# A change to a kernel

A Trainium2 kernel in raw Bass. Each change is traced through the code before it is run; then its result is given, and at the end why.

## The inputs

From the reference program:

~~~python
D_MODEL = 1024
BATCH = 1
SEQ = 256
DEPTH = 2
HEAD_DIM = 64
ROPE_THETA = 10000.0
EPS = 1e-6
Q_BLOCK = 128
A_HEADS = 4
MOBA_BLOCK = 256
MOBA_TOPK = 3
B_HEADS = 8
B_KV_HEADS = 2
WINDOW = 128
C_HEADS = 4
C_HALF = HEAD_DIM // 2
N_BRANCH = 3
D_FF = 2816
CONV_W = 3
A_W = A_HEADS * HEAD_DIM
B_QW = B_HEADS * HEAD_DIM
B_KVW = B_KV_HEADS * HEAD_DIM
C_W = C_HEADS * HEAD_DIM
IN_SIZES = (A_W, A_W, A_W, B_QW, B_KVW, B_KVW, C_W, C_W, C_W, N_BRANCH * D_MODEL)
IN_COLS = sum(IN_SIZES)
SPLIT_POINTS = tuple(np.cumsum(IN_SIZES)[:-1].tolist())
RWKV_HEADS = 8
RWKV_HEAD_DIM = 64
RWKV_WIDTH = RWKV_HEADS * RWKV_HEAD_DIM
DECAY_LORA = 64
AAA_LORA = 64
GATE_LORA = 128
RWKV_GN_EPS = 64e-5
RWKV_COLS = 3 * RWKV_WIDTH + DECAY_LORA + AAA_LORA + GATE_LORA
CONF_WIDTH = 256
CONF_CONV_WIDTH = 31
CONF_COLS = 2 * CONF_WIDTH
SHORT_WIDTH = 256
SHORT_CONV_WIDTH = 3
SHORT_COLS = 3 * SHORT_WIDTH
N_BRANCHES = 3
GATE_COLS = N_BRANCHES * D_MODEL
N_EXPERTS = 8
TOP_K = 2
def setup_inputs(seed=0):
    out = dict(first_inputs(seed))
    for name, value in second_inputs(seed + 1).items():
        if name != "x":
            out[name + "_2"] = value
    return out
def setup_inputs(seed=0):
    import zlib
    import numpy as np
    out = dict(_drawn_inputs(seed))
    spreads = {}
    factors = {'qn_a': 7.883,
     'kn_a': 8.0,
     'qn_b': 8.0,
     'kn_b': 8.0,
     'sinks': 7.046,
     'qn_c': 3.396,
     'kn_c': 3.256,
     'subln': 3.274,
     'conv_b': 4.725,
     'rwkv_w2_2': 8.0,
     'rwkv_a0_2': 5.546,
     'rwkv_k_k_2': 43.535,
     'rwkv_k_a_2': 7.489,
     'rwkv_ln_g_2': 30.483,
     'rwkv_ln_b_2': 29.517,
     'conf_dw_b_2': 5.206,
     'conf_ln_g_2': 21.696,
     'conf_ln_b_2': 23.408}
    for name, (base, spread) in spreads.items():
        noise = np.random.default_rng([zlib.crc32(name.encode()), seed]).standard_normal(out[name].shape)
        drawn = base * np.exp(spread * noise) if base else spread * noise
        out[name] = __import__('jax').numpy.asarray(drawn.astype(out[name].dtype))
    for name, factor in factors.items():
        out[name] = (out[name] * factor).astype(out[name].dtype)
    return out
~~~

## The kernel

This version passes the check below. Parts that the changes do not touch are left out, as marked.

~~~python
from contextlib import ExitStack
import numpy as np
import concourse.bass as bass
from concourse import mybir
F32 = mybir.dt.float32
F32R = mybir.dt.float32r
ALU = mybir.AluOpType
ACT = mybir.ActivationFunctionType
AX = mybir.AxisListType
P = 128
SEQ = 256
TB = SEQ // P
D = 1024
KT = D // P
DEPTH = 2
FF = 2816
FJ = FF // 256
N_EXP = 8
MORE = 3
UNIT = 2048
HD = 64
# ... lines 22 to 36 left out
FFN = 3 * FJ
MIX2_0 = DEPTH * LAYER1
FFN_0 = MIX2_0 + MIX2
MIX2_1 = FFN_0 + FFN
MOE_0 = MIX2_1 + MIX2
N_UNITS = MOE_0 + N_EXP * FFN
# ... lines 43 to 48 stand in the diff
    order = []
    for j in range(FJ):
# ... lines 51 to 66 left out
        self.at = [i % early if i < turnover else (i - turnover) % late for i in range(FFN)]
# ... lines 68 to 71 left out
    def last_user(self, i):
        b = self.at[i % FFN]
        return next(u for u in range(i - 1, i - 1 - FFN, -1) if self.at[u % FFN] == b)
# ... lines 75 to 84 left out
HOME = homes()
MOE_SLOT = Rotation(MOE_RING, MOE_RING_LATE, MOE_TURNOVER)
MOE_PART = Rotation(MOE_SPLIT, MOE_SPLIT_LATE, MOE_SPLIT_TURNOVER)
# ... lines 88 to 90 left out
        self.at, self.size = {}, 0
    def add(self, name, width):
        self.at[name] = (self.size, width)
# ... lines 94 to 112 left out
PAR = param_names()
# ... lines 114 to 116 left out
        self.sem, self.known, self.where = sem, known, where
        self.now, self.steps, self.kind, self.start = 0, {}, "once", 0
    def done(self, *key):
        key = self._named(key)
        self.now += 1
        self.steps[key] = (self.kind, self.now - self.start)
        return self.sem, 1
    def _value(self, kind, n, lag=0):
        if kind == "once":
            return n
        base, per = self.known.get("base", 1), self.known.get("per", 1)
# ... lines 128 to 132 left out
    def of(self, *key):
        last = self._named(key)
        key = last if last in self.steps or last in self.known else key
        return self.sem, self._value(*(self.steps.get(key) or self.known.get(key, ("once", 1))))
    def before(self, *key):
        return self.sem, self._value(*self.known.get(key, ("turn", 1)), lag=1)
    def last(self):
        return self.sem, self._value(self.kind, self.now - self.start)
    def same(self, key, as_key):
        self.steps[self._named(key)] = self.steps[self._named(as_key)]
    def enter(self):
        self.kind, self.start = "turn", self.now
# ... lines 145 to 149 left out
        self.kind, self.start = "after", self.now
        self.where["turn"], self.where["last"] = self.where["turns"], True
def emit(nc, known, stream, par_d, cst_d, rows_d, x_d, out_d, n_stages):
    turn_rows_d = nc.dram_tensor("turn_rows", (SEQ, D), F32).ap()
    slot_rows_d = nc.dram_tensor("slot_rows", (N_EXP - 1 + MORE + 1, P, D), F32).ap()
    ctx = ExitStack()
    with ctx:
        def sb(name, width):
            return ctx.enter_context(nc.sbuf_tensor(name, [P, -(-width // 8) * 8], F32))[:, 0:width]
        where = {"turn": None, "turns": None, "last": False}
        def steps(name):
            return Steps(ctx.enter_context(nc.semaphore(name)), known.get(name, {}), where)
# ... lines 162 to 167 stand in the diff
        group_rows = sb("group_rows", 2 * 512)
        xres = sb("xres", TB * D)
# ... lines 170 to 177 left out
        Z = sb("Z", 21504)
        z_at = nc.sbuf_base - 4 * 21504
        def rounded(name, at, width, base=None):
            return nc.alloc_sbuf_tensor_at(name, [P, width], F32R, offset=(z_at if base is None else base) + 4 * at)[:, :]
# ... lines 182 to 233 left out
        banks = [ctx.enter_context(nc.psum_tensor(f"bank{i}", [P, 512], F32))[:, :] for i in range(8)]
# ... lines 235 to 237 left out
        def ct(name, i=0, n=None):
            a, w = CST.at[name]
            return cst[:, a + i:a + (w if n is None else i + n)]
        small_at = {}
        def sm(name, width):
            if name not in small_at:
                used = sum(w for _, w in small_at.values())
                assert used + width <= 512
                small_at[name] = (used, width)
            a, w = small_at[name]
            return small[:, a:a + w]
        s_swapped = [ctx.enter_context(nc.semaphore(f"halves_swapped{b}")) for b in range(2)]
        T = steps("matmul_done")
        A = steps("scalar_done")
# ... lines 252 to 257 stand in the diff
        s_x = [ctx.enter_context(nc.semaphore(f"x{tb}_loaded")) for tb in range(TB)]
        s_norm_rows = ctx.enter_context(nc.semaphore("norm_rows_loaded"))
        s_group_rows = ctx.enter_context(nc.semaphore("group_rows_loaded"))
# ... lines 261 to 279 left out
        def moe_slot(i):
            b = MOE_SLOT.at[i]
            return home(b) if b < RING else (yT, xT)[b - RING]
# ... lines 283 to 300 left out
        def ffn_tile(kind, j):
# ... lines 302 to 307 stand in the diff
        for h in range(4):
# ... lines 309 to 414 left out
        xr = xres.rearrange("p (b n) -> p b n", b=TB)
# ... lines 416 to 423 left out
        y_hi, y_lo = rounded("y_hi", 1024, D, gates_at), rounded("y_lo", 1024 + D, D, gates_at)
        pick = gates[:, 3072:3328].rearrange("p (b n) -> p b n", b=TB)
        pickw = gates[:, 3328:3584].rearrange("p (b n) -> p b n", b=TB)
        pickT = rounded("pickT", 3584, TB * P, gates_at)
        pickw_sum = gates[:, 3840:4096]
# ... lines 429 to 431 left out
        def slot_table(name):
            a, w = slot_tables[name]
            return sm("gsum", 16)[:, 0:w] if name == "slot_share" else gates[:, 5120 + a:5120 + a + w]
        slot_rows = [[gates[:, 5120:5120 + D], Z[:, 12288:12288 + D]], [gates[:, a:a + D] for a in (1024, 1024 + D)]]
        xe_hi, xe_lo = (rounded(n, a, KT * P).rearrange("p (k n) -> p k n", k=KT)
                        for n, a in (("xe_hi", 13440), ("xe_lo", 14464)))
        hT_hi, hT_lo = (rounded(n, a, 512).rearrange("p (b n) -> p b n", b=2) for n, a in (("hT_hi", 15488), ("hT_lo", 16000)))
# ... lines 439 to 445 stand in the diff
        conf = Z[:, 3584:4608].rearrange("p (t n) -> p t n", n=SEQ)
# ... lines 447 to 461 left out
        stmp = Z[:, 20992:21504]
# ... lines 463 to 476 left out
        def grow(v, shape, axis):
            return v.unsqueeze(axis).broadcast_to(shape)
# ... lines 479 to 482 left out
        def _(sp):
# ... lines 484 to 519 left out
            if n_stages == 4:
                def load(i, expert):
                    sp.dma_start(moe_slot(i), stream[expert * FFN + (MOE_0 + i)]).then_inc(s_moe_slot[MOE_SLOT.at[i]], 16)
# ... lines 523 to 527 left out
                def turn(n, peeled, expert, next_expert=None):
# ... lines 529 to 535 stand in the diff
                        else:
                            sp.wait_ge(*V.before("moe_lo", user % FFN))
# ... lines 538 to 562 stand in the diff
            if n_stages >= 3:
                sp.wait_ge(*G.of("final"))
            sp.wait_ge(s_out, 32)
        @block.tensor
        def _(pe):
# ... lines 568 to 575 left out
                    t = nc.tensor.transpose(turn_bank(k)[:, at:at + P], src[:, tb, k * P:(k + 1) * P], ct("ident"))
# ... lines 577 to 747 left out
                                r = nc.tensor.transpose(banks[7][:, at], wide_norms[:, at], ct("ident"))
# ... lines 749 to 752 left out
                            r = nc.tensor.transpose(banks[3][:, tb * P:(tb + 1) * P], vb_rows[:, tb * P:(tb + 1) * P], ct("ident"))
# ... lines 754 to 1078 left out
            if n_stages == 4:
                mixer(1, MIX2_1)
                sel = sm("tables", 6 * 24).rearrange("p (t c) -> p t c", t=6)[:, 0:2, :]
# ... lines 1082 to 1087 left out
                for k in range(KT):
                    for tb in range(TB):
                        r = mm(banks[2 + k // 4][:, (k % 4) * P:(k % 4 + 1) * P], xr[:, tb, k * P:(k + 1) * P],
                               pick[:, tb, :], start=(tb == 0), stop=(tb == TB - 1))
                    if k % 4 == 3:
# ... lines 1093 to 1101 stand in the diff
                        i = MOE_UNIT[(kind, j)]
                        if i >= 2:
                            pe.wait_ge(*V.of("moe_lo", i))
                        else:
                            pe.wait_ge(*(V.of("first_lo", i) if peeled else V.before("moe_lo", i)))
                        for q in range(4):
                            k = q + 4 * (kind == "far")
# ... lines 1109 to 1116 stand in the diff
                            pe.wait_ge(*V.of("hT", j - 1))
                        for c in range(2):
# ... lines 1119 to 1130 stand in the diff
                        for c, half in order:
# ... lines 1132 to 1141 left out
                    for j in range(FJ):
                        if j == 0:
                            pe.wait_ge(*(V.of("xe0", 0) if peeled else V.before("xe", 0)))
                        elif j >= 2:
                            pe.wait_ge(*V.of("moe_hidden", j - 2))
                        up("near", j)
# ... lines 1148 to 1162 stand in the diff
                                r = mm(banks[7][:, 256:257], pick[:, tb, :], ct("token", tb, 1), start=(tb == 0), stop=(tb == TB - 1))
# ... lines 1164 to 1169 stand in the diff
                            if k % 4 == 3:
# ... lines 1171 to 1188 left out
        def _(sc):
# ... lines 1190 to 1611 left out
            if n_stages == 4:
# ... lines 1613 to 1625 left out
                def turn(n, peeled, last=False):
                    where["turn"] = n
                    order = moe_order()
                    def hT(j):
                        sc.wait_ge(*T.of("turned_hidden", j))
                        if j >= 2:
                            sc.wait_ge(*T.of("moe_down", j - 2))
# ... lines 1633 to 1638 stand in the diff
                            act_(y_rows[:, half:half + 1], ct("ones", 0, 1), ACT.Copy).then_inc(*A.done("y", half))
                        else:
                            sc.wait_ge(*T.before("moe_down", FJ - 1))
                            act_(y_rows[:, at], banks[half], ACT.Copy).then_inc(*A.done("y", half))
                    for i in range(2, FFN + 2):
                        at = i % FFN
                        if i < FFN or not last:
                            sc.wait_ge(*(moe_loaded(i, n) if i < FFN else moe_loaded(i - FFN, n + 1)))
                            user = MOE_PART.last_user(i)
# ... lines 1648 to 1653 left out
                        if kind == "far":
                            sc.wait_ge(*T.of("moe_far", j))
                            if j >= 2:
                                sc.wait_ge(*V.of("moe_hidden", j - 2))
# ... lines 1658 to 1676 stand in the diff
                load_turns(sc)
                with sc.Fori(1, where["turns"]) as n:
                    turn(n, False)
# ... lines 1680 to 1685 stand in the diff
                for tb in range(TB):
                    layer_norm_sum("ln2", 1, tb)
        @block.vector
        def _(ve):
            where["last"] = False
            v = nc.vector
            def own():
                ve.wait_ge(*V.last())
# ... lines 1694 to 2173 left out
                v.tensor_tensor(flat(a_), flat(kk), flat(t2), ALU.mult).then_inc(*V.done("at", l))
# ... lines 2175 to 2300 left out
                        v.tensor_tensor(invs[0][:, hs, :], other, grow(ct("near"), [P, 4, 64], 1), ALU.mult)\
# ... lines 2302 to 2374 left out
                            v.tensor_tensor(stmp, flat(state), banks[3], ALU.add).then_inc(*V.done("stmp", l, c))
# ... lines 2376 to 2433 left out
            if n_stages == 4:
# ... lines 2435 to 2473 left out
                v.tensor_tensor(wgt[:, :, 0:8], wv, grow(sm("wsum", 2), [P, TB, 8], 2), ALU.mult)\
                    .then_inc(*V.done("weights"))
# ... lines 2476 to 2487 stand in the diff
                one_hot(pick, 0, "sel", "pick0")
                first_split(1)
                def xe_low(ready, key):
                    for i in range(2):
# ... lines 2492 to 2526 stand in the diff
                                           in1=y_hi[:, at].bitcast(F32), op0=ALU.mult, op1=ALU.subtract).then_inc(*key)
# ... lines 2528 to 2544 stand in the diff
                        ve.wait_ge(*L.last())
                        v.tensor_tensor(row, row, over, ALU.add).then_inc(*L.done("slot_row"))
# ... lines 2547 to 2564 left out
                def add_slot_rows(tb, step):
# ... lines 2566 to 2568 left out
                    if step == 0:
                        ve.wait_ge(*A.of("scaled_rows", tb))
                        v.scalar_tensor_tensor(out=first, in0=first, scalar=share[:, tb:tb + 1], in1=xr[:, tb, :],
                                               op0=ALU.mult, op1=ALU.add).then_inc(*L.done("slots_added", tb))
                    else:
# ... lines 2574 to 2582 stand in the diff
                            .then_inc(*V.done("hT", j))
                    for i in range(2, FFN + 2):
                        at = i % FFN
                        if i < FFN or not last:
                            ve.wait_ge(*A.of("moe_hi", at))
                            v.tensor_tensor(moe_part(w_lo, at), moe_slot(at), moe_part(w_hi, at).bitcast(F32), ALU.subtract)\
                                .then_inc(*V.done("moe_lo", at))
                        kind, j = order[i - 2]
                        if kind == "far":
                            ve.wait_ge(*A.of("moe_silu", j))
                            if j >= 2:
                                ve.wait_ge(*T.of("turned_hidden", j - 2))
                            elif not peeled:
# ... lines 2596 to 2616 stand in the diff
                            if not last:
                                xe_low("xe", "xe")
                            hT(FJ - 1)
# ... lines 2620 to 2623 left out
                with ve.Fori(1, where["turns"]) as n:
# ... lines 2625 to 2637 stand in the diff
                layer_norm("ln2", 1, "x2", lambda tb, half: T.of("last_scattered", tb, half), add_last, by_half=True)
            V.steps[("final",)] = (V.kind, V.now - V.start)
        @block.gpsimd
        def _(po):
            where["last"] = False
            g = nc.gpsimd
            def own():
                po.wait_ge(*G.last())
# ... lines 2646 to 2730 left out
            if n_stages == 4:
# ... lines 2732 to 2760 left out
                for tb in range(TB):
                    for k in range(2):
# ... lines 2763 to 2765 left out
                        g.indirect_dma_start(slot_rows[tb][k], None, slots_d, bass.IndirectOffsetOnAxis(ap=at, axis=0))\
# ... lines 2767 to 2773 stand in the diff
    i, j = np.meshgrid(np.arange(P), np.arange(P), indexing="ij")
    c["ident"] = (i == j).astype(f)
# ... lines 2776 to 2779 left out
        half = dim // 2
# ... lines 2781 to 2788 left out
    same = i // CHUNK == j // CHUNK
# ... lines 2790 to 2825 left out
    stream, par = np.empty((N_UNITS, P, UNIT), np.float32), {}
    at = [0]
# ... lines 2828 to 2832 left out
        for kind, j in ffn_order():
# ... lines 2834 to 2836 left out
        for kind, j in moe_order():
# ... lines 2838 to 2851 left out
        two = lambda n: np.tile(x[n][l], 2).reshape(P, 1)
# ... lines 2853 to 2881 left out
    rows = np.stack([np.concatenate([x[n][l] for n in ("ln1_g_2", "ln1_b_2", "ln2_g_2", "ln2_b_2", "rwkv_ln_g_2",
                                                       "rwkv_ln_b_2")]) for l in range(DEPTH)])
# ... lines 2884 to 2899 left out
~~~

## The check

Each version is built for the chip and then run in the instruction-level simulator with its race detector on. The run must end, and the outputs must be finite and agree with the reference within bounds. A version can fail by a data race, a semaphore race, a deadlock, NaN or inf, wrong values, a read of memory that it has not written, or a refusal by the build. The simulator fills memory that was never written with NaN and refuses most reads of bytes that still belong to an earlier tile.

## Change 1, to the kernel above

~~~diff
--- before.py
+++ after.py
@@ -43,6 +43,9 @@
 RING = 4
 MOE_RING, MOE_RING_LATE, MOE_TURNOVER = 6, 5, 18
 MOE_SPLIT, MOE_SPLIT_LATE, MOE_SPLIT_TURNOVER = 4, 3, 24
+TAIL = P // 4
+TURNS = N_EXP + MORE
+TAIL_COLUMN = N_EXP + TURNS
 SLOTS_ADDED = [("near", 7), ("down", 5), ("down", 7), ("down", 9)]
 SPLIT = 3
 def ffn_order():
@@ -162,6 +165,7 @@
         ring = sb("ring", RING * UNIT)
         ring_at = nc.sbuf_base - 4 * RING * UNIT
         par = sb("par", PAR.size)
+        par_at = nc.sbuf_base - 4 * (-(-PAR.size // 8) * 8)
         cst = sb("cst", CST.size)
         norm_rows = sb("norm_rows", 2 * D)
         norm_rows_at = nc.sbuf_base - 4 * 2 * D
@@ -252,6 +256,8 @@
         V = steps("vector_done")
         G = steps("pool_done")
         L = steps("last_turn_rows_found")
+        TQ = steps("tail_rows_gathered")
+        AQ = steps("tail_rows_rounded")
         s_head = ctx.enter_context(nc.semaphore("head_loaded"))
         s_const = ctx.enter_context(nc.semaphore("const_loaded"))
         s_par = ctx.enter_context(nc.semaphore("par_loaded"))
@@ -302,6 +308,11 @@
             return summed(kind) if wide(kind, j) else banks[2 if kind == "gate" else 6]
         def cols3(i):
             return slice(i * P, (i + 1) * P)
+        def scattered(tb, half):
+            return banks[4 + 2 * tb + half]
+        def tail_tile(i):
+            return slice(i * TAIL, (i + 1) * TAIL)
+        tail_up, tail_y, turned_tail, tail_pickT = banks[2][:, 0:P], banks[3][:, 0:SEQ], banks[7][:, 0:P], banks[5][:, SEQ:2 * SEQ]
         QK_TILES = {0: 0, 1: 1, 2: 2, 3: 3, 6: 4, 7: 5, 8: 6, 9: 7, 10: 8, 12: 9, 13: 10, 14: 11, 15: 12}
         QK_PAIRS = [(0, 2), (2, 2), (4, 2), (6, 2), (8, 1), (9, 2), (11, 2)]
         JOBS = []
@@ -439,7 +450,15 @@
         turn_rows = Z[:, 12288:12288 + D]
         row_at_and_back = ctx.enter_context(nc.sbuf_tensor("row_at", [P, 8], mybir.dt.uint32))
         row_at, rows_back_at = row_at_and_back[:, 0:1], row_at_and_back[:, 1:1 + 2 * TB]
-        turn_cells = ctx.enter_context(nc.sbuf_tensor("turn_cells", [1, 2 + MORE], mybir.dt.int32))[:, :]
+        turn_cells = ctx.enter_context(nc.sbuf_tensor("turn_cells", [1, 16], mybir.dt.int32))[:, :]
+        xq = par[:, 0:KT * TAIL]
+        yq_hi, yq_lo = (rounded(n, a, SEQ, par_at) for n, a in (("yq_hi", 0), ("yq_lo", 512)))
+        act_q, hid_q = (par[:, a:a + w].rearrange("p (b n) -> p b n", b=2) for a, w in ((1024, P), (1280, 2 * P)))
+        hTq = par[:, 1536:1536 + P].rearrange("p (b n) -> p b n", b=2)
+        pick_q = par[:, 2048:2048 + TB * TAIL].rearrange("p (b n) -> p b n", b=TB)
+        pickw_q = par[:, 2176:2176 + TB * P].rearrange("p (b n) -> p b n", b=TB)
+        pickTq = rounded("pickTq", 2432, TB * P, par_at)
+        pickwq_sum = par[:, 2688:2688 + TB * P]
         rkv = Z[:, 0:3584].rearrange("p (t n) -> p t n", n=SEQ)
         r_, k_, v_ = rkv[:, 0:4, :], rkv[:, 4:8, :], rkv[:, 8:12, :]
         wa, pg = rkv[:, 12, :], rkv[:, 13, :]
@@ -529,7 +548,9 @@
                     where["turn"] = n
                     for i in range(2, FFN if next_expert is None else FFN + 2):
                         user = MOE_SLOT.last_user(i)
-                        if user >= 2:
+                        if next_expert is None and user >= 0:
+                            sp.wait_ge(*T.of("moe_unit", user))
+                        elif user >= 2:
                             sp.wait_ge(*V.of("moe_lo", user))
                         elif peeled:
                             sp.wait_ge(*(V.of("first_lo", user) if user >= 0 else first_free(i)))
@@ -538,25 +559,23 @@
                         if i < FFN:
                             load(i, expert)
                         else:
+                            if i == FFN and peeled:
+                                next_expert = next_expert()
                             load(i - FFN, next_expert)
-                def further(n):
-                    return sp.value_load(turn_cells[0:1, bass.ds(n - (N_EXP - 1), 1)], min_val=0, max_val=N_EXP - 1)
+                def expert_of(n):
+                    return sp.value_load(turn_cells[0:1, bass.ds(n, 1)], min_val=0, max_val=N_EXP - 1)
+                def second_expert():
+                    sp.wait_ge(*V.of("turns"))
+                    return sp.value_load(turn_cells[0:1, 1:2], min_val=0, max_val=N_EXP - 1)
                 for i in range(2):
                     sp.wait_ge(*first_free(i))
                     load(i, 0)
-                turn(0, True, 0, 1)
-                with sp.Fori(1, N_EXP - 1) as n:
-                    turn(n, False, n, n + 1)
+                turn(0, True, 0, second_expert)
                 load_turns(sp)
-                turn(N_EXP - 1, False, N_EXP - 1)
-                first_further = sp.value_load(turn_cells[0:1, 1:2], min_val=0, max_val=N_EXP - 1)
-                with sp.If(N_EXP - 1 < where["turns"]):
-                    for i in range(FFN, FFN + 2):
-                        sp.wait_ge(*V.of("moe_lo", MOE_SLOT.last_user(i)))
-                        load(i - FFN, first_further)
-                    with sp.Fori(N_EXP, where["turns"] + 1) as n:
-                        turn(n, False, further(n), further(n + 1))
+                with sp.Fori(1, where["turns"]) as n:
+                    turn(n, False, expert_of(n), expert_of(n + 1))
                 where["last"] = True
+                turn(where["turns"], False, expert_of(where["turns"]))
             for tb in range(TB):
                 sp.wait_ge(*(V.of("x2", 1, tb) if n_stages == 4 else V.of("final")))
                 sp.dma_start(out_rows[:, tb, :], xr[:, tb, :]).then_inc(s_out, 16)
@@ -1093,9 +1112,21 @@
                         r.then_inc(*T.done("gather0", k // 4))
                 def scatter(tb, half):
                     for y in (y_hi, y_lo):
-                        r = mm(banks[2 + 4 * tb + half], pickT[:, tb * P:(tb + 1) * P], y[:, half * 512:(half + 1) * 512],
-                               start=(y is y_hi), stop=(y is y_lo))
+                        mm(scattered(tb, half), pickT[:, tb * P:(tb + 1) * P], y[:, half * 512:(half + 1) * 512],
+                           start=(y is y_hi), stop=False)
+                    for q in range(2):
+                        rows = tail_tile(2 * half + q)
+                        for y in (yq_hi, yq_lo):
+                            r = mm(scattered(tb, half)[:, q * SEQ:(q + 1) * SEQ], pickTq[rows, tb * P:(tb + 1) * P], y[rows, :],
+                                   start=False, stop=(y is yq_lo))
                     return r
+                def gather_tail():
+                    pe.wait_ge(*L.of("pick_q"))
+                    for k in range(KT):
+                        for tb in range(TB):
+                            r = mm(banks[3][:, k * TAIL:(k + 1) * TAIL], xr[:, tb, k * P:(k + 1) * P], pick_q[:, tb, :],
+                                   start=(tb == 0), stop=(tb == TB - 1))
+                    r.then_inc(*TQ.done("gathered"))
                 def turn(n, peeled, last=False):
                     where["turn"] = n
                     def up(kind, j):
@@ -1109,8 +1140,34 @@
                             for a, b in ((xe_hi, w_hi), (xe_lo, w_hi), (xe_hi, w_lo)):
                                 r = mm(banks[4 + j % 2], a[:, k, :], moe_part(b, i)[:, q * 512:(q + 1) * 512],
                                        start=(k == 0 and a is xe_hi and b is w_hi), stop=(k == KT - 1 and b is w_lo))
+                        if last:
+                            r = up_tail(kind, j, i)
                         r.then_inc(*T.done("moe_unit", i))
                         T.same((f"moe_{kind}", j), ("moe_unit", i))
+                    def up_tail(kind, j, i):
+                        if kind == "near" and j:
+                            pe.wait_ge(*V.of("tail_hidden", j - 1))
+                        for q in range(4):
+                            k = q + 4 * (kind == "far")
+                            w = moe_slot(i)[:, q * 512:(q + 1) * 512].rearrange("p (g f n) -> p g f n", g=2, f=4)
+                            for f in range(4):
+                                r = mm(tail_up[tail_tile(f), :].rearrange("p (g n) -> p g n", g=2),
+                                       xq[:, k * TAIL:(k + 1) * TAIL], w[:, :, f, :], start=(k == 0), stop=(k == KT - 1))
+                        return r
+                    def turn_tail(j):
+                        pe.wait_ge(*V.of("tail_hidden", j))
+                        if j:
+                            pe.wait_ge(*A.of("hTq", j - 1))
+                        nc.tensor.transpose(turned_tail, hid_q[:, j % 2, :], ct("ident")).then_inc(*T.done("turned_tail", j))
+                    def down_tail(j, i):
+                        pe.wait_ge(*A.of("hTq", j))
+                        for c in range(2):
+                            for f in range(4):
+                                r = mm(tail_y[tail_tile(f), :], hTq[:, j % 2, tail_tile(c)],
+                                       moe_slot(i)[:, c * D + f * SEQ:c * D + (f + 1) * SEQ],
+                                       start=(j == 0 and c == 0), stop=(j == FJ - 1 and c == 1))
+                        if j == FJ - 1:
+                            r.then_inc(*T.done("tail_y"))
                     def turn_hidden(j):
                         pe.wait_ge(*V.of("moe_hidden", j))
                         if j:
@@ -1119,12 +1176,16 @@
                             r = nc.tensor.transpose(banks[6][:, c * P:(c + 1) * P], hid_m[:, j % 2, c * P:(c + 1) * P],
                                                     ct("ident"))
                         r.then_inc(*T.done("turned_hidden", j))
+                        if last:
+                            turn_tail(j)
                     def down(j):
                         i = MOE_UNIT[("down", j)]
                         pe.wait_ge(*V.of("moe_lo", i))
                         pe.wait_ge(*V.of("hT", j))
                         if j == 0:
                             pe.wait_ge(*A.of("y", 1))
+                        if last:
+                            down_tail(j, i)
                         order = [(c, half) for c in range(2) for half in range(2)]
                         if last and j == FJ - 1:
                             order = [(c, half) for half in range(2) for c in range(2)]
@@ -1148,15 +1209,18 @@
                         if j == 0:
                             pe.wait_ge(*(V.of("xe0", 1) if peeled else V.before("xe", 1)))
                         up("far", j)
+                        if j == FJ - 1 and last:
+                            pe.wait_ge(*V.of("moe_hidden", j - 1))
+                            for tb in range(TB):
+                                nc.tensor.transpose(banks[5][:, tb * P:(tb + 1) * P], pickw[:, tb, :], ct("ident"))
+                                r = nc.tensor.transpose(tail_pickT[:, tb * P:(tb + 1) * P], pickw_q[:, tb, :], ct("ident"))
+                            r.then_inc(*T.done("pickT"))
                         if j:
                             turn_hidden(j - 1)
                         if j >= 2:
                             down(j - 2)
-                        if j == 8 and last:
-                            pe.wait_ge(*V.of("pickw"))
-                            for tb in range(TB):
-                                r = nc.tensor.transpose(banks[7][:, tb * P:(tb + 1) * P], pickw[:, tb, :], ct("ident"))
-                            r.then_inc(*T.done("pickT"))
+                        if j == 8 and peeled:
+                            gather_tail()
                         if j == 4 and not last:
                             pe.wait_ge(*V.of("pick"))
                             for tb in range(TB):
@@ -1164,6 +1228,8 @@
                             r.then_inc(*T.done("row_at"))
                     if not last:
                         pe.wait_ge(s_gathered, n * 16 + 16)
+                        if peeled:
+                            pe.wait_ge(*AQ.of("xq"))
                         for k in range(KT):
                             r = nc.tensor.transpose(banks[2 + k // 4][:, (k % 4) * P:(k % 4 + 1) * P],
                                                     turn_rows[:, k * P:(k + 1) * P], ct("ident"))
@@ -1633,6 +1699,18 @@
                         elif not peeled:
                             sc.wait_ge(*T.before("moe_down", FJ - 1))
                         act_(hT_hi[:, j % 2, :], banks[6][:, 0:256], ACT.Copy).then_inc(*A.done("hT", j))
+                    def silu_tail(j):
+                        if j >= 2:
+                            sc.wait_ge(*V.of("tail_hidden", j - 2))
+                        act_(act_q[:, j % 2, :], tail_up[:, 0:64], ACT.Silu).then_inc(*A.done("tail_silu", j))
+                    def turned_tail_out(j):
+                        sc.wait_ge(*T.of("turned_tail", j))
+                        if j >= 2:
+                            sc.wait_ge(*T.of("moe_down", j - 2))
+                        turned = turned_tail.rearrange("p (c g n) -> p c g n", c=2, g=2)
+                        for g in range(2):
+                            act_(hTq[64 * g:64 * g + 64, j % 2, :].rearrange("p (c n) -> p c n", c=2), turned[64 * g:64 * g + 64, :, g, :],
+                                 ACT.Copy).then_inc(*A.done("hTq", j))
                     for half in range(2):
                         at = slice(half * 512, (half + 1) * 512)
                         if peeled:
@@ -1658,19 +1736,30 @@
                             elif not peeled:
                                 sc.wait_ge(*V.before("moe_hidden", FJ - 1))
                             act_(act_m[:, j % 2, :], banks[4 + j % 2][:, 0:256], ACT.Silu).then_inc(*A.done("moe_silu", j))
+                            if last:
+                                silu_tail(j)
                             if j:
                                 hT(j - 1)
+                                if last:
+                                    turned_tail_out(j - 1)
+                            if peeled and j == 9:
+                                sc.wait_ge(*TQ.of("gathered"))
+                                act_(xq, banks[3][:, 0:KT * TAIL], ACT.Copy).then_inc(*AQ.done("xq"))
                             if last and j in (1, 2):
                                 act_(xr[:, j - 1, :], xr[:, j - 1, :], ACT.Copy, scale=ALPHA).then_inc(*A.done("scaled_rows", j - 1))
-                            if j == 9 and last:
+                            if j == FJ - 1 and last:
                                 sc.wait_ge(*T.of("pickT"))
-                                act_(pickw_sum, banks[7][:, 0:256], ACT.Copy, accum_out=sm("slot_weight", 1))\
+                                act_(pickw_sum, banks[5][:, 0:256], ACT.Copy, accum_out=sm("slot_weight", 1))\
+                                    .then_inc(*A.done("slot_weight"))
+                                act_(pickwq_sum, tail_pickT, ACT.Copy, accum_out=sm("tail_weight", 1))\
                                     .then_inc(*A.done("slot_weight"))
                         if (kind, j) == ("down", FJ - 3):
                             for x in range(0 if last else 2):
                                 sc.wait_ge(*T.of("gather", x))
                                 act_(flat(xe_hi[:, 4 * x:4 * x + 4, :]), banks[2 + x], ACT.Copy).then_inc(*A.done("xe", x))
                             hT(FJ - 1)
+                            if last:
+                                turned_tail_out(FJ - 1)
                 A.enter()
                 turn(0, True)
                 A.again()
@@ -1680,6 +1769,8 @@
                 A.leave()
                 turn(where["turns"], False, True)
                 sc.wait_ge(*L.of("res2", 1, 1))
+                sc.wait_ge(*T.of("tail_y"))
+                act_(yq_hi, tail_y, ACT.Copy, scale=sm("tail_weight", 1)).then_inc(*A.done("last_yq"))
                 for half in range(2):
                     sc.wait_ge(*T.of("last_half", half))
                     y_high(half, A.done("last_y", half))
@@ -2476,12 +2567,12 @@
                 ve.wait_ge(*T.of("places"))
                 v.tensor_copy(place[:, :, 0:8], banks[1][:, 0:16].rearrange("p (b e) -> p b e", b=TB))\
                     .then_inc(*V.done("place"))
-                v.tensor_scalar(sm("full", 8), banks[1][:, 16:24], P + 0.5, None, ALU.is_gt).then_inc(*V.done("full"))
+                v.tensor_copy(sm("count", 8), banks[1][:, 16:24]).then_inc(*V.done("count"))
                 own()
                 def one_hot(dst, n, times, key):
                     for tb in range(TB):
                         which = tables[:, 0:48] if times == "sel" else tables[:, 96:144]
-                        at = bass.ds(n + 24 * tb, 1)
+                        at = bass.ds(n + (24 * tb + (0 if key == "pick0" else N_EXP)), 1)
                         v.tensor_scalar(dst[:, tb, :], ct("slots"), tables[:, 48:96][:, at], which[:, at],
                                         ALU.is_equal, ALU.mult).then_inc(*V.done(key))
                 ve.wait_ge(*V.of("place"))
@@ -2492,35 +2583,66 @@
                         ve.wait_ge(*A.of(ready, i))
                         v.tensor_tensor(flat(xe_lo[:, 4 * i:4 * i + 4, :]), banks[2 + i],
                                         flat(xe_hi[:, 4 * i:4 * i + 4, :]).bitcast(F32), ALU.subtract).then_inc(*V.done(key, i))
-                v.tensor_tensor_scan(sm("nth", 8), ct("ones", 0, 8), sm("full", 8), 0.0, ALU.mult, ALU.add)\
+                count, biggest, runs, over_cap = sm("count", 8), sm("biggest", 8), sm("runs", 8), sm("full", 8)
+                turn_of, more_of, cap = sm("turn_of", 8), sm("more_of", 8), sm("cap", 8)
+                rows = TURNS + 1
+                mine, further = (par[:, a:a + 8 * rows].rearrange("p (q e) -> p q e", q=rows) for a in (1024, 1120))
+                which = par[:, 1216:1216 + 8 * rows].rearrange("p (q e) -> p q e", q=rows)
+                shift, whom = par[:, 1312:1312 + rows], par[:, 1328:1328 + rows]
+                theirs = par[:, 2048:2048 + 8 * 6 * rows].rearrange("p (q t e) -> p q t e", q=rows, t=6)
+                v.memset(biggest, 0.0).then_inc(*V.done("biggest"))
+                v.memset(runs, 0.0).then_inc(*V.done("biggest"))
+                v.tensor_reduce(sm("most", 1), count[:, 1:8], AX.X, ALU.max).then_inc(*V.done("biggest"))
+                own()
+                v.tensor_scalar(biggest[:, 1:8], count[:, 1:8], sm("most", 1), None, ALU.is_equal).then_inc(*V.done("biggest"))
+                own()
+                v.tensor_tensor_scan(runs, ct("ones", 0, 8), biggest, 0.0, ALU.mult, ALU.add).then_inc(*V.done("biggest"))
+                own()
+                v.scalar_tensor_tensor(out=biggest, in0=runs, scalar=1.0, in1=biggest, op0=ALU.is_equal, op1=ALU.mult)\
+                    .then_inc(*V.done("biggest"))
+                own()
+                v.tensor_scalar(cap, biggest, float(TAIL), float(P), ALU.mult, ALU.add).then_inc(*V.done("cap"))
+                own()
+                v.tensor_tensor(over_cap, count, cap, ALU.is_gt).then_inc(*V.done("full"))
+                v.scalar_tensor_tensor(out=turn_of, in0=runs, scalar=0.5, in1=ct("slots", 0, 8), op0=ALU.is_gt, op1=ALU.subtract)\
+                    .then_inc(*V.done("turn_of"))
+                own()
+                v.tensor_tensor_scan(sm("nth", 8), ct("ones", 0, 8), over_cap, 0.0, ALU.mult, ALU.add)\
                     .then_inc(*V.done("nth"))
-                own()
-                v.tensor_scalar(turn_cells[:, 0:1], sm("nth", 8)[0:1, 7:8], float(N_EXP - 1), None, ALU.add)\
-                    .then_inc(*V.done("cells"))
-                v.tensor_scalar(turn_cells[:, 1 + MORE:2 + MORE], sm("nth", 8)[0:1, 7:8], 0.0, None, ALU.mult)\
-                    .then_inc(*V.done("cells"))
-                mine = sm("mine", 8 * MORE).rearrange("p (q e) -> p q e", q=MORE)
-                which = sm("which", 8 * MORE).rearrange("p (q e) -> p q e", q=MORE)
-                theirs = stmp[:, 0:8 * 6 * MORE].rearrange("p (q t e) -> p q t e", q=MORE, t=6)
-                for q in range(MORE):
-                    v.scalar_tensor_tensor(out=mine[:, q, :], in0=sm("nth", 8), scalar=q + 1.0, in1=sm("full", 8),
-                                           op0=ALU.is_equal, op1=ALU.mult).then_inc(*V.done("mine"))
-                own()
-                v.tensor_tensor(which, mine, grow(ct("slots", 0, 8), [P, MORE, 8], 1), ALU.mult).then_inc(*V.done("which"))
-                for q in range(MORE):
-                    v.tensor_tensor(theirs[:, q, :, :], grow(mine[:, q, :], [P, 6, 8], 1), every[:, :, 0:8], ALU.mult)\
-                        .then_inc(*V.done("theirs"))
-                own()
-                v.tensor_reduce(sm("whom", MORE), which, AX.X, ALU.add).then_inc(*V.done("whom"))
-                for q in range(MORE):
-                    v.tensor_reduce(every[:, :, 8 + q:9 + q].rearrange("p t c -> p (t c)"), theirs[:, q, :, :], AX.X, ALU.add)\
-                        .then_inc(*V.done("column"))
-                own()
-                v.tensor_copy(turn_cells[:, 1:1 + MORE], sm("whom", MORE)[0:1, :]).then_inc(*V.done("cells"))
-                v.tensor_scalar(place[:, :, 8:8 + MORE], place[:, :, 8:8 + MORE], -float(P), None, ALU.add)\
-                    .then_inc(*V.done("cells"))
+                v.tensor_tensor(turn_of, biggest, turn_of, ALU.subtract).then_inc(*V.done("turn_of"))
+                own()
+                v.tensor_scalar(sm("last_turn", 1), sm("nth", 8)[:, 7:8], float(N_EXP - 1), None, ALU.add).then_inc(*V.done("last_turn"))
+                v.scalar_tensor_tensor(out=more_of, in0=sm("nth", 8), scalar=float(N_EXP - 1), in1=over_cap, op0=ALU.add, op1=ALU.mult)\
+                    .then_inc(*V.done("more_of"))
+                xe_low("xe0", "xe0")
+                own()
+                v.tensor_copy(turn_cells[:, 0:1], sm("last_turn", 1)[0:1, :]).then_inc(*V.done("cells"))
+                v.scalar_tensor_tensor(out=turn_of, in0=biggest, scalar=sm("last_turn", 1), in1=turn_of, op0=ALU.mult, op1=ALU.max)\
+                    .then_inc(*V.done("turn_of"))
+                v.tensor_tensor(further[:, 0:TURNS, :], grow(more_of, [P, TURNS, 8], 1), grow(ct("slots", 1, TURNS), [P, TURNS, 8], 2),
+                                ALU.is_equal).then_inc(*V.done("further"))
+                own()
+                v.tensor_tensor(mine[:, 0:TURNS, :], grow(turn_of, [P, TURNS, 8], 1), grow(ct("slots", 0, TURNS), [P, TURNS, 8], 2),
+                                ALU.is_equal).then_inc(*V.done("mine"))
+                v.tensor_copy(mine[:, TURNS, :], biggest).then_inc(*V.done("mine"))
+                own()
+                v.tensor_tensor(mine[:, 0:TURNS, :], mine[:, 0:TURNS, :], further[:, 0:TURNS, :], ALU.add).then_inc(*V.done("mine"))
+                v.tensor_tensor(further[:, 0:TURNS, :], further[:, 0:TURNS, :], grow(cap, [P, TURNS, 8], 1), ALU.mult).then_inc(*V.done("further"))
+                v.tensor_scalar(further[:, TURNS, :], biggest, float(P), None, ALU.mult).then_inc(*V.done("further"))
+                own()
+                v.tensor_tensor(which, mine, grow(ct("slots", 0, 8), [P, rows, 8], 1), ALU.mult).then_inc(*V.done("which"))
+                v.tensor_reduce(shift, further, AX.X, ALU.add).then_inc(*V.done("shift"))
+                v.tensor_tensor(theirs, grow(mine, [P, rows, 6, 8], 2), grow(every[:, :, 0:8], [P, rows, 6, 8], 1), ALU.mult)\
+                    .then_inc(*V.done("theirs"))
+                own()
+                v.tensor_reduce(whom, which, AX.X, ALU.add).then_inc(*V.done("whom"))
+                v.tensor_reduce(every[:, :, N_EXP:N_EXP + rows].rearrange("p t c -> p c t"), theirs, AX.X, ALU.add)\
+                    .then_inc(*V.done("column"))
+                own()
+                v.tensor_copy(turn_cells[:, 1:TURNS], whom[0:1, 1:TURNS]).then_inc(*V.done("cells"))
+                v.tensor_tensor(place[:, :, N_EXP:N_EXP + rows], place[:, :, N_EXP:N_EXP + rows], grow(shift, [P, TB, rows], 1),
+                                ALU.subtract).then_inc(*V.done("cells"))
                 V.same(("turns",), ("cells",))
-                xe_low("xe0", "xe0")
                 def y_low(half, key):
                     at = slice(half * 512, (half + 1) * 512)
                     v.scalar_tensor_tensor(out=y_lo[:, at], in0=banks[half], scalar=sm("slot_weight", 1),
@@ -2528,17 +2650,18 @@
                 def find_slot_rows(part):
                     row, over, hot = (slot_table(n).rearrange("p (b e) -> p b e", b=TB) for n in ("slot_row", "slot_over", "slot_hot"))
                     rank = sm("rank", 16).rearrange("p (b e) -> p b e", b=TB)
-                    experts = ct("slots", 0, 8)
                     if part == 0:
-                        v.tensor_scalar(slot_table("slot_first"), experts, float(P), None, ALU.mult).then_inc(*L.done("slot_first"))
-                        v.tensor_scalar(slot_table("slot_more"), experts, -float(P), float(P * (N_EXP - 2)), ALU.mult, ALU.add)\
+                        v.tensor_scalar(slot_table("slot_first"), sm("turn_of", 8), float(P), None, ALU.mult).then_inc(*L.done("slot_first"))
+                        v.tensor_scalar(slot_table("slot_more"), sm("nth", 8), float(P), float(P * (N_EXP - 2)), ALU.mult, ALU.add)\
                             .then_inc(*L.done("slot_more"))
-                        v.tensor_scalar(over, place[:, :, 0:8], P - 0.5, None, ALU.is_gt).then_inc(*L.done("slot_over"))
+                        v.tensor_tensor(over, place[:, :, 0:8], grow(sm("cap", 8), [P, TB, 8], 1), ALU.is_ge).then_inc(*L.done("slot_over"))
                         v.tensor_scalar(slot_table("slot_end"), sm("nth", 8)[:, 7:8], float(P), P * (N_EXP - 1) - 0.5, ALU.mult, ALU.add)\
                             .then_inc(*L.done("slot_end"))
                         ve.wait_ge(*L.last())
-                        v.scalar_tensor_tensor(out=slot_table("slot_more"), in0=sm("nth", 8), scalar=float(P), in1=slot_table("slot_more"),
-                                               op0=ALU.mult, op1=ALU.add).then_inc(*L.done("slot_more"))
+                        v.tensor_tensor(slot_table("slot_more"), slot_table("slot_more"), slot_table("slot_first"), ALU.subtract)\
+                            .then_inc(*L.done("slot_more"))
+                        ve.wait_ge(*L.last())
+                        v.tensor_tensor(slot_table("slot_more"), slot_table("slot_more"), sm("cap", 8), ALU.subtract).then_inc(*L.done("slot_more"))
                         v.tensor_tensor(row, place[:, :, 0:8], grow(slot_table("slot_first"), [P, TB, 8], 1), ALU.add).then_inc(*L.done("slot_row"))
                         ve.wait_ge(*L.last())
                         v.tensor_tensor(over, over, grow(slot_table("slot_more"), [P, TB, 8], 1), ALU.mult).then_inc(*L.done("slot_over"))
@@ -2574,9 +2697,25 @@
                         ve.wait_ge(*L.of("slots_added", tb))
                         v.scalar_tensor_tensor(out=xr[:, tb, :], in0=second, scalar=share[:, TB + tb:TB + tb + 1], in1=first,
                                                op0=ALU.mult, op1=ALU.add).then_inc(*L.done("res2", 1, tb))
+                def pick_tail():
+                    for tb in range(TB):
+                        v.tensor_scalar(pick_q[:, tb, :], ct("slots", 0, TAIL), place[:, tb, TAIL_COLUMN:TAIL_COLUMN + 1],
+                                        sel[:, tb, TAIL_COLUMN:TAIL_COLUMN + 1], ALU.is_equal, ALU.mult).then_inc(*L.done("pick_q"))
+                def weigh_tail():
+                    for tb in range(TB):
+                        v.tensor_scalar(pickw_q[:, tb, :].rearrange("p (h n) -> p h n", h=4), grow(ct("slots", 0, TAIL), [P, 4, TAIL], 1),
+                                        place[:, tb, TAIL_COLUMN:TAIL_COLUMN + 1], wgt[:, tb, TAIL_COLUMN:TAIL_COLUMN + 1],
+                                        ALU.is_equal, ALU.mult).then_inc(*V.done("pickw"))
                 def turn(n, peeled, last=False):
                     where["turn"] = n
                     order = moe_order()
+                    def hidden_tail(j):
+                        ve.wait_ge(*A.of("tail_silu", j))
+                        if j >= 2:
+                            ve.wait_ge(*T.of("turned_tail", j - 2))
+                        v.tensor_tensor(hid_q[:, j % 2, :].rearrange("p (g n) -> p g n", g=2), grow(act_q[:, j % 2, :], [P, 2, 64], 1),
+                                        grow(tail_up[:, 64:P], [P, 2, 64], 1), ALU.mult)\
+                            .then_inc(*V.done("tail_hidden", j))
                     def hT(j):
                         ve.wait_ge(*A.of("hT", j))
                         v.tensor_tensor(hT_lo[:, j % 2, :], banks[6][:, 0:256], hT_hi[:, j % 2, :].bitcast(F32), ALU.subtract)\
@@ -2596,21 +2735,27 @@
                                 ve.wait_ge(*T.before("turned_hidden", FJ - 1))
                             v.tensor_tensor(hid_m[:, j % 2, :], act_m[:, j % 2, :], banks[4 + j % 2][:, 256:512], ALU.mult)\
                                 .then_inc(*V.done("moe_hidden", j))
+                            if last:
+                                hidden_tail(j)
                         if kind == "far" and j:
                             hT(j - 1)
+                            if peeled and j == 7:
+                                pick_tail()
                             if peeled and 3 <= j < 7:
                                 find_slot_rows(j - 3)
                             if j == 7 and last:
                                 one_hot(pickw, n, "wgt", "pickw")
+                                weigh_tail()
                             if j == 2 and not last:
                                 ve.wait_ge(*(T.of("gather0", 1) if peeled else T.before("gather", 1)))
                                 one_hot(pick, n + 1, "sel", "pick")
                             if j == 5 and not last:
                                 ve.wait_ge(*T.of("row_at"))
                                 v.tensor_copy(row_at, banks[7][:, 256:257]).then_inc(*V.done("row_at"))
-                            if j == 9 and last:
+                            if j == FJ - 1 and last:
                                 ve.wait_ge(*A.of("slot_weight"))
-                                v.tensor_scalar(pickT, banks[7][:, 0:256], 0.0, None, ALU.is_gt).then_inc(*V.done("pickT"))
+                                v.tensor_scalar(pickT, banks[5][:, 0:256], 0.0, None, ALU.is_gt).then_inc(*V.done("pickT"))
+                                v.tensor_scalar(pickTq, tail_pickT, 0.0, None, ALU.is_gt).then_inc(*V.done("pickT"))
                         if last and (kind, j) in SLOTS_ADDED:
                             add_slot_rows(*divmod(SLOTS_ADDED.index((kind, j)), 2))
                         if (kind, j) == ("down", FJ - 3):
@@ -2625,13 +2770,16 @@
                     turn(n, False)
                 V.leave()
                 turn(where["turns"], False, True)
+                ve.wait_ge(*A.of("last_yq"))
+                v.scalar_tensor_tensor(out=yq_lo, in0=tail_y, scalar=sm("tail_weight", 1), in1=yq_hi.bitcast(F32),
+                                       op0=ALU.mult, op1=ALU.subtract).then_inc(*V.done("last_yq"))
                 for half in range(2):
                     ve.wait_ge(*A.of("last_y", half))
                     y_low(half, V.done("last_y", half))
                 own()
                 def add_last(tb, half, total):
                     d = xr[:, tb, half * 512:(half + 1) * 512]
-                    return v.scalar_tensor_tensor(out=d, in0=banks[2 + 4 * tb + half], scalar=1.0, in1=d, op0=ALU.mult,
+                    return v.scalar_tensor_tensor(out=d, in0=scattered(tb, half), scalar=1.0, in1=d, op0=ALU.mult,
                                                   op1=ALU.add, accum_out=total)
                 for tb in range(TB):
                     ve.wait_ge(*L.of("res2", 1, tb))
@@ -2767,7 +2915,8 @@
                             .then_inc(s_slots_back[2 * tb + k], 16)
                 ln("ln2", 1, "x2")
             G.steps[("final",)] = (G.kind, G.now - G.start)
-    return {"matmul_done": T.steps, "scalar_done": A.steps, "vector_done": V.steps, "pool_done": G.steps, "last_turn_rows_found": L.steps}
+    return {"matmul_done": T.steps, "scalar_done": A.steps, "vector_done": V.steps, "pool_done": G.steps, "last_turn_rows_found": L.steps,
+            "tail_rows_gathered": TQ.steps, "tail_rows_rounded": AQ.steps}
 def constants():
     f = np.float32
     c = {}
~~~

### Trace

1. Hunks in order.
- Constants: `TAIL` = 32, `TURNS` = 11, `TAIL_COLUMN` = 19; `par_at`; semaphores `TQ`, `AQ`.
- Bank views: `scattered` = banks 4 to 7, `tail_up` in bank 2, `tail_y` in bank 3, `turned_tail` in bank 7, `tail_pickT` in bank 5.
- `turn_cells` grows to 16; `xq`, `yq_hi`, `yq_lo`, `act_q`, `hid_q`, `hTq`, `pick_q`, `pickw_q`, `pickTq`, `pickwq_sum` overlay `par`.
- Sync: the last turn waits on `moe_unit`; experts come from `turn_cells`; one loop replaces two.
- Tensor: `scatter` gains K=32 matmuls; `gather_tail`, `up_tail`, `turn_tail`, `down_tail`; the `pickT` transposes move to bank 5 at j = 10.
- Scalar: `silu_tail`, `turned_tail_out`, the `xq` copy, `tail_weight`, `yq_hi`.
- Vector: new turn tables, `find_slot_rows`, `pick_tail`, `weigh_tail`, `hidden_tail`, `pickTq`, `yq_lo`, `add_last` via `scattered`.
- The return value gains `TQ` and `AQ`.

2. `scatter`, tb = 0, half = 0, bank 4. Two full-array matmuls write columns 0:512. Then q = 0 has `rows` = 0:32: two matmuls from `pickTq[0:32, 0:128]` and `yq_hi[0:32]`, `yq_lo[0:32]` into columns 0:256. Then q = 1 has `rows` = 32:64, into columns 256:512 of the same bank. For half = 1 the rows are 64:96 and 96:128, both into bank 5; tb = 1 repeats this on banks 6 and 7. Every output spans all 128 partitions, so all four quadrants are shared.

3. Does anything separate q = 0 from q = 1? The loop body is `rows = tail_tile(2 * half + q)` followed by `mm(...)`, with no `pe.wait_ge` and no `then_inc` between them; only the last `r` is returned. The Trainium skill, "TensorE: Matmul & The Clock Gate", states that the operands' start partition picks the row tile and that K=32 matmuls in distinct row groups run concurrently, a few nanoseconds apart. The Trainium skill, "PSUM — Partial Sum Buffer", states that different row tiles cannot access one bank at the same time, that software must synchronise them, and that a collision is per bank and quadrant whatever the columns. In-order completion does not prevent overlap. The body of `mm` is left out; the same helper is used for streams of back-to-back matmuls, and nothing printed gives it a wait. This is an unordered pair of PSUM writes to one bank, met in each of the four `scatter` calls on every schedule.

4. Accumulation flags in `scatter`. Only the first `y_hi` matmul has `start`, which clears bank 4's bits and then sets all 512 columns. The tail matmuls with `start=False` add. After q = 0 ends with `stop=True`, q = 1 still adds on other columns. The sums themselves are right.

5. `up_tail`. For k = 0, f = 0 to 3 each use `start=True` into partitions 0:32, 32:64, 64:96, 96:128 of bank 2. These are four quadrants, so no group clears another's bits, and column tiles may share a bank. `w` splits 512 columns as g = 2, f = 4, n = 64, so the output is 128 columns: 64 gate, 64 up. `down_tail` has the same shape in bank 3: f picks quadrant and 256 output columns, `start` only at j = 0, c = 0. Partition group f of `tail_y` holds columns f*256 onward, matching `2 * half + q` in `scatter`.

6. Reuse of `tail_up`. `up("near", j)` waits `V.of("tail_hidden", j - 1)`; `hidden_tail` itself waits `A.of("tail_silu", j)`, so both readers of step j−1 are done, and the scalar and vector reads of bank 2 are ordered against each other. `silu_tail(j)` stands behind `sc.wait_ge(*T.of("moe_far", j))`, and that step is now the last `up_tail` matmul. At j = 0 bank 2 was last read by `xe_low` of the previous turn; the wait `V.before("xe", 0)` covers it. No cycle arises: `tail_hidden` j−1 needs only `far` j−1, which is already issued.

7. Slot lifetime. In the last turn the tensor engine reads `moe_slot(i)` directly. Sync answers with `sp.wait_ge(*T.of("moe_unit", user))` for `user >= 0`. `down_tail(j, i)` precedes the main `down` matmuls; the line that names `moe_unit` for a down unit is left out.

8. `xq` and bank 3 in the peeled turn. `pick_tail` at far 7 raises `L` `pick_q`; `gather_tail` waits for it. `pick_q` (2048:2112) overwrites `theirs` (2048:2624), whose reader precedes an `own()`. The gather groups run k by k, each `start` clearing only bits, so finished columns keep their data. Bank 3's earlier reader `xe_low("xe0", "xe0")` is covered by `V.of("xe0", 1)` at j = 0. The scalar copy waits `TQ.of("gathered")`, and the later transposes into banks 2 and 3 wait `AQ.of("xq")`. `par[0:256]` is written before its first read in the last turn.

9. `turned_tail`, bank 7. `turn_tail(j)` waits `A.of("hTq", j - 1)`, the second of the two copies, since `done` overwrites the key. `turned_tail_out(j)` waits `T.of("moe_down", j - 2)` before rewriting `hTq[:, j % 2]`. `hid_q` reuse waits `turned_tail` j−2. With `hid_q` duplicated over g, the transpose gives partitions (g, n) and columns (f, slot); f = 2c + g, so `turned[64g:64g+64, :, g, :]` yields hidden index c*128 + g*64 + n. The layout is consistent.

10. Bank 5 at j = 10. Bank 5 last served j = 9; the transposes wait `V.of("moe_hidden", 9)`, which follows `moe_silu` 9 and, in vector program order, the `pickw` writes at j = 7. The old `V.of("pickw")` wait is dropped, but the count of the later step on the same semaphore includes those increments. Scalar reads both halves, and vector waits `A.of("slot_weight")`, the second one. `pickw_q` (2176:2432), `pickTq` (2432:2688) and `pickwq_sum` (2688:2944) do not overlap. `PAR.size` is left out.

11. `yq_hi` overlays `xq` (0:256). The write waits `T.of("tail_y")`, after the last `up_tail`. `yq_lo` waits `last_yq`. Vector issues `yq_lo` before `y_low`; the waits that precede the `scatter` calls are left out, as are those that free banks 4 to 7.

12. Turn tables. With biggest expert b: `turn_of` = biggest − (runs − e), giving e below b, e − 1 above b, and max(last_turn, b) at b. `more_of` = nth + 7 is compared with slots 1 to 11, so the first overflow gets turn 7 and the last turn shifts up. Columns reach 8 + 12 = 20 of 24. `expert_of(n + 1)` reads at most cell 10, written by `turn_cells[:, 1:TURNS]`. `second_expert` waits `V.of("turns")`. `slot_more` = 128*nth + 768 − first − cap gives row 896 for the first overflow token, that is turn 7. `small` loses `mine` and `which` (48 words) and gains about 51; its earlier fill is not printed.

13. Ranking. The build could refuse only on unseen sizes, which remains a possibility. The tables, waits and layouts traced in steps 4 to 12 close or rest on omitted lines. The row-tile writes of steps 2 and 3 into one bank have no wait and occur in every run, in the final scatter. The forecast is a PSUM bank conflict, reported as a data race.

Verdict before the run: it fails with a data race (chance of passing: 27 in 100).

### Result

The version failed with a data race.

~~~text
PsumBankConflict: PSUM bank conflict (core 0): PE WRITE(bank4) and the earlier PE WRITE(bank4) both use PSUM bank 4, partitions 0-31, and nothing orders them: the earlier instruction is PE instruction #14536 and engine PE is only synchronized with PE instructions through #14526. PSUM collision: two Tensor Engine matmuls from different row tiles (stationary operands at SBUF partitions 0 and 32, tiling mode 32x128) write the same PSUM bank quadrant (partitions 0-127 and 0-127) without ordering. The PE array runs different row tiles of one tiling mode concurrently; on trn2 this is NRT error 1004 (PSUM_COLLISION) at 4 or more fp32 columns per matmul and silently wrong sums at 1-2 columns.
Prior Instruction I-15521 :  PE Matmult out=[dt.float32@bank4_set:[[512, 128], [1, 256]]] in=[dt.float32r@yq_lo_100_set:[[256, 32], [1, 256]], dt.float32r@pickTq_101_set:[[256, 32], [1, 128]]] start_tensor_calc=False stop_tensor_calc=True tile_size=(32, 128) tile_position=(0, 0) 
Current Instruction I-15522 :  PE Matmult out=[dt.float32@bank4_set+256:[[512, 128], [1, 256]]] in=[dt.float32r@yq_hi_99_set+8192:[[256, 32], [1, 256]], dt.float32r@pickTq_101_set+8192:[[256, 32], [1, 128]]] start_tensor_calc=False stop_tensor_calc=False tile_size=(32, 128) tile_position=(32, 0) 
~~~

## Trying a fix

Step 3 of the trace found this fault. The prior I-15521 is the `yq_lo` matmul of `q` = 0, `tile_position=(0, 0)`; the current I-15522 is the `yq_hi` matmul of `q` = 1, `tile_position=(32, 0)`. Both write bank 4. Each `scatter` call needs a completion wait between them.

~~~diff
--- before.py
+++ after.py
@@ -1120,4 +1120,7 @@
                             r = mm(scattered(tb, half)[:, q * SEQ:(q + 1) * SEQ], pickTq[rows, tb * P:(tb + 1) * P], y[rows, :],
                                    start=False, stop=(y is yq_lo))
+                        if q == 0:
+                            r.then_inc(*T.done("tail_scattered", tb, half))
+                            pe.wait_ge(*T.last())
                     return r
                 def gather_tail():
~~~

The wait holds `q` = 1 until the last `q` = 0 matmul completes, in all four calls. The next call writes another bank. `T` gains four increments, all on earlier tensor instructions, so no cycle arises; keyed waits should follow the new counts. The left-out count helpers and call site are a small risk. Wrong values from the new turn tables or tail layout could have been hidden, since the run stopped before the outputs were compared. Chance of passing: 85 in 100.

The patched version stopped with an error in the simulator.

~~~text
RuntimeError: I-15527: start=False matmul into bank4 outside an open accumulation group in that PSUM bank (none started, already stopped, or the data belongs to another group): missing start=True?
~~~

### A second try, on top of the first

The first try's cause held: the bank conflict is gone, and a second fault that it hid now shows. I-15527 is likely the `yq_hi` matmul of `q` = 1 in the first `scatter` call, since I-15521 was the last matmul of `q` = 0 and the wait's instructions come between. The `y_hi` matmul opens one group over bank 4. The change's `stop=(y is yq_lo)` is already true at `q` = 0, so the group is closed after columns 0:256 have been added. At `q` = 1, `yq_hi` then asks with `start=False` to add on columns 256:512, in a bank whose group is "already stopped". The sums would survive on the chip, as step 4 says, but the check wants one open group. The stop has to move to the call's last matmul; `start=True` at `q` = 1 would lose the main rows' product.

~~~diff
--- before.py
+++ after.py
@@ -1119,5 +1119,5 @@
                         for y in (yq_hi, yq_lo):
                             r = mm(scattered(tb, half)[:, q * SEQ:(q + 1) * SEQ], pickTq[rows, tb * P:(tb + 1) * P], y[rows, :],
-                                   start=False, stop=(y is yq_lo))
+                                   start=False, stop=(q == 1 and y is yq_lo))
                         if q == 0:
                             r.then_inc(*T.done("tail_scattered", tb, half))
~~~

Each call now opens its bank once with `y_hi` and closes it once with the `yq_lo` matmul of `q` = 1, so all four tail matmuls stand in an open group. Readers wait for the call's last matmul, after the stop. `up_tail` and `down_tail` close groups by quadrant and ran without complaint. The remaining risk is wrong values from the new turn tables, the tail layout or rounding, which no run has compared yet. Chance of passing: 85 in 100.

The patched version passed the check.

The runs confirm the wait for the bank conflict and the moved `stop` for the group error; nothing was run on a chip. The wait cures the fault, adding only the order that the two row tiles need and giving up the overlap of `q` = 0 and `q` = 1. The `stop` hunk satisfies only the check. The tail's layout and turn tables agree with the reference on the input run. No other printed place needs the mend.

## Why change 1 failed

The rule that decides the case is in the Trainium skill, "PSUM — Partial Sum Buffer": software must order writes from different row tiles of one tiling mode to one bank and quadrant, whatever the columns. The earlier `scatter` held only full-array matmuls, which have no second row tile. Queue order orders issue and completion, not the time in between; a wait on the completed `q` = 0 matmul does.

The second fault has another rule. For these matmuls the check allows `start=False` only in a group still open in their bank, so here the stop belongs on the last matmul of the call. By the same page a stop has no observable effect on hardware: the bits stay set, and `q` = 1 would have added correctly with either stop.

The missing wait, by contrast, would harm a chip: at 256 columns per matmul the page gives error 1004.

The trace in hindsight. Steps 2 and 3 decided it. Step 3 rested on the unprinted `mm`; the first run confirmed that nothing orders the pair. Step 4 is right about the sums on the chip, but it did not ask whether the check accepts a `start=False` matmul after a stop. That was the second fault, visible in the same lines and hidden until the wait was added.

Step 12 has three inexact statements. "loses `mine` and `which` (48 words)" omits `sm("whom", MORE)`: 51 go, 51 come. "biggest − (runs − e)" should use `runs` > 0.5, which differs when counts tie. "`more_of` = nth + 7" leaves out the factor `over_cap`, which makes it 0 for an expert that does not overflow. In step 6, "needs only `far` j−1" leaves out the wait of `hidden_tail(j - 1)` on `turned_tail` j−3; that transpose is issued earlier, so the absence of a cycle stands.

The version built, settling the doubts on `PAR.size` and `small`. Steps 7 and 11 rested on left-out lines; the patched version passed with those lines unchanged.

To carry over. When a change slices matmul operands to part of the 128 partitions, so that matmuls fall on different row tiles, list the PSUM bank and quadrants each writes: writes from different row tiles of one tiling mode into one bank and quadrant must be ordered by a wait on completion or an explicit drain, even on disjoint columns. Then follow each bank's accumulation group to its end, and put the stop on the last matmul that adds to it.
